# A change to a kernel

A Trainium2 kernel in raw Bass. Each change is traced through the code before it is run; then its result is given, and at the end why.

## The inputs

From the reference program:

~~~python
D_MODEL = 1024
BATCH = 1
SEQ = 256
DEPTH = 2
N_MEM = 256
EPS = 1e-6
A_WIDTH = 512
CONV_WIDTH = 3
POOL_WINDOWS = (2, 4, 8, 16)
POOL_GROUP = 128
B_WIDTH = 512
C_HEADS = 8
C_LATENT = 128
C_HEAD_DIM = 64
IDX_HEADS = 8
IDX_DIM = 64
DSA_TOPK_MAX = 256
Q_BLOCK = 128
REL_BUCKETS = 32
REL_MAX_DIST = 128
D_HEADS = 4
D_KEY = 128
D_VAL = 128
CHUNK = 64
X_HEADS = 4
X_HEAD_DIM = 256
N_KEYS = 128
N_EXPERTS = 16384
PEER_HEADS = 8
PEER_QDIM = 256
PEER_HALF = 128
PEER_TOPK = 16
PEER_BLOCK = 128
EVEN_SPLITS = (512, 512, 512, 512)
ODD_SPLITS = (1024, 128, 512, 64, 8, 512, 512, 512, 512)
EVEN_IN = 2048
ODD_IN = 3784
MIX_WIDTH = 1024
BLOCK = 128
MLA_HEADS = 8
MLA_Q_LORA = 256
MLA_KV_LORA = 128
MLA_NOPE = 64
MLA_ROPE = 32
MLA_V = 64
ROPE_BASE = 10000.0
DIL_HEADS = 8
DIL_HEAD_DIM = 64
DIL_PATTERNS = ((128, 1), (512, 4), (2048, 16))
SWA_Q_HEADS = 16
SWA_KV_HEADS = 2
SWA_HEAD_DIM = 64
SWA_WINDOW = 128
D_FF = -(-8 * D_MODEL // (3 * 256)) * 256
N_ODD = DEPTH // 2
def setup_inputs(seed=0):
    out = dict(first_inputs(seed))
    for name, value in second_inputs(seed + 1).items():
        if name != "x":
            out[name + "_2"] = value
    return out
def setup_inputs(seed=0):
    import zlib
    import numpy as np
    out = dict(_drawn_inputs(seed))
    spreads = {}
    factors = {'even_pool_scale': 2.901,
     'odd_kv_norm': 8.0,
     'odd_hg_norm': 6.684,
     'mem_norm': 5.988,
     'xattn_norm': 7.456,
     'peer_norm': 4.487,
     'e_q_norm_2': 7.498,
     'e_kv_norm_2': 4.002,
     'ffn_norm_2': 2.745,
     'o_sinks_2': 3.558}
    for name, (base, spread) in spreads.items():
        noise = np.random.default_rng([zlib.crc32(name.encode()), seed]).standard_normal(out[name].shape)
        drawn = base * np.exp(spread * noise) if base else spread * noise
        out[name] = __import__('jax').numpy.asarray(drawn.astype(out[name].dtype))
    for name, factor in factors.items():
        out[name] = (out[name] * factor).astype(out[name].dtype)
    return out
~~~

## The kernel

This version passes the check below. Parts that the changes do not touch are left out, as marked.

~~~python
from contextlib import ExitStack
import concourse.bass as bass
from concourse import mybir
import numpy as np
P = 128
T = 256
NT = T // P
D = 1024
DC = D // P
EPS = 1e-6
BLK = 1024
SLOTS = 2
NBUF = 4
BANKS = 4
ALL_BANKS = 8
FAR = -3.0e38
GONE = -3.3e38
NEG = -1.0e30
N_KEYS = 128
KTOP = 16
PH = 8
DSA_TOPK = 64
D_FF = 2816
FC = D_FF // P
LEVELS = (1, 2, 4, 8, 16, 32, 64, 128)
# ... lines 26 to 28 left out
ALU = mybir.AluOpType
ACT = mybir.ActivationFunctionType
AX = mybir.AxisListType
VECS = [("mix_norm", 16), ("xattn_norm", 16), ("peer_norm", 16), ("mem_norm", 8), ("final_norm", 8),
# ... lines 33 to 39 left out
NVEC = _n
CST = {"ident": 0, "ones": 128, "iota": 256}
NCST = 384
NORMS = [("mix0", DC, "mix_norm", 0), ("mem", DC, "mem_norm", 0), ("x0", DC, "xattn_norm", 0),
# ... lines 44 to 47 left out
NORM_NO = {n[0]: i for i, n in enumerate(NORMS)}
ADDS = {"mix0": "even_out", "x0": "x0o", "peer0": None, "mix1": "odd_out", "x1": "x1o", "peer1": None,
        "mix2": "e_out", "ffn0": "ffn0d", "mix3": "o_out", "ffn1": "ffn1d"}
def attention_items(kind):
    heads = {"x0": 4, "x1": 4, "dsa": 8, "mla": 16, "swa": 16}[kind]
    return [(h, tt) for h in range(heads) for tt in range(NT)]
ATT_LAG_PT, ATT_LAG_O = 2, 5
DEEP = 4
def plan_groups():
    groups, blocks = [], []
    def g(key, reader):
        groups.append((key, reader))
    def lin(name, n, reader, per=1):
        for m in range(n):
            g((name, m), reader)
            for b in range(per):
                blocks.append(((name, m, b), (name, m)))
    def att(kind, reader):
        items = attention_items(kind)
        for i in range(len(items) + ATT_LAG_O):
            if i < len(items):
                g((kind, "S", i), reader)
            if 0 <= i - ATT_LAG_PT < len(items):
                g((kind, "PT", i - ATT_LAG_PT), "act")
            if 0 <= i - ATT_LAG_O < len(items):
                g((kind, "O", i - ATT_LAG_O), "dve")
        for tt in range(NT):
            for half in range(2):
                g((kind, "OT", tt, half), "both")
    def norm(name):
        g(("norm", name), "act")
    def keys_values(l):
        x = f"x{l}"
        lin(x + "k", 8, "act")
        if l == 0:
            norm(x)
        for hh in range(2):
            for tt in range(NT):
                g((x + "v", hh, tt), "act")
            for kp in range(4):
                blocks.append(((x + "v", hh, kp), (x + "v", hh, NT - 1)))
    def cross(l):
        x = f"x{l}"
        if l == 0:
            keys_values(0)
        else:
            norm(x)
        lin(x + "q", 8, "act")
        att(x, "act")
        lin(x + "o", 8, "dve")
# ... lines 98 to 106 left out
                for f in range(2):
                    g((p + "s", tt, b, f), "act")
        if l == 0:
            keys_values(1)
        for tt in range(NT):
            g((p + "slotT", tt), "act")
        for q in range(T // 4):
            g((p + "G", q), "act")
        for n in range(N_KEYS):
            g((p + "U", n), "act")
            blocks.append(((p + "u", n), (p + "U", n)))
            blocks.append(((p + "v", n), ("peer", l, n)))
    norm("mix0")
    for m in range(16):
        g(("even_in", m), "act")
        blocks.append((("even_in", m, 0), ("even_in", m)))
        if m == 7:
            norm("mem")
    blocks.append((("pool",), ("pool", 3)))
    for j in range(4):
        g(("pool", j), "both")
    lin("even_out", 8, "dve")
    cross(0)
    peer(0)
    norm("mix1")
# ... lines 132 to 136 left out
    for tt in range(NT):
# ... lines 138 to 140 left out
    for tt in range(NT):
        g(("iw", tt), "dve")
    g(("ckvT",), "act")
    for tt in range(NT):
# ... lines 145 to 148 left out
        for half in range(2):
# ... lines 150 to 171 left out
    for tt in range(NT):
# ... lines 173 to 184 left out
    for tt in range(NT):
# ... lines 186 to 188 left out
    def ffn(l):
        norm(f"ffn{l}")
        for m in range(FC):
            g((f"ffn{l}gu", m, 0), "act")
            g((f"ffn{l}gu", m, 1), "dve")
            for b in range(2):
                blocks.append(((f"ffn{l}gu", m, b), (f"ffn{l}gu", m, b)))
        lin(f"ffn{l}d", 8, "dve", per=3)
# ... lines 197 to 200 left out
    for tt in range(NT):
# ... lines 202 to 209 left out
def build_stacks(nc, x, mem, vecs, cst, w_stream, iw_w, sinks, rel_bias, c_cnt, c_neg, c_masks, c_bucket,
                 c_rope, c_dil, c_swa, out):
    groups, blocks = plan_groups()
    NO = {key: n for n, (key, _) in enumerate(groups)}
    BNO = {key: n for n, (key, _) in enumerate(blocks)}
    reader = ["dve" if r == "both" else r for _, r in groups]
    both_no = {key: n for n, key in enumerate(key for key, r in groups if r == "both")}
    assert len(NO) == len(groups) and len(BNO) == len(blocks)
    seen, rank = {"act": 0, "dve": 0}, []
    for r in reader:
        seen[r] += 1
        rank.append(seen[r])
    bank_of, before, holder, turn = [], [], {}, 0
    for n, (key, _) in enumerate(groups):
        looped = key[0] in ("peer0G", "peer0U", "peer1G", "peer1U")
        turn = key[1] % BANKS if looped else 0 if groups[n - 1][0][0] in ("peer0U", "peer1U") else turn
        bank_of.append(turn)
        before.append(holder.get(turn))
        holder[turn] = n
        turn = (turn + 1) % ALL_BANKS
    with ExitStack() as ctx:
        def sb(name, shape, dt=F32):
            return ctx.enter_context(nc.sbuf_tensor(name, shape, dt))
        def sem(name):
            return ctx.enter_context(nc.semaphore(name))
        def stage(*wanted):
            with ExitStack() as scope:
                held = [scope.enter_context(nc.sbuf_tensor(name, [P] + list(shape), dt)) for name, shape, dt in wanted]
                return [t[tuple([slice(None)] * (len(w[1]) + 1))] for t, w in zip(held, wanted)]
        AR = 32768 - DC * T
        h = stage(("h_before", [AR], F32), ("h", [DC, T], F32))[1]
        (gates,) = stage(("gates", [N_KEYS, T], F32))
        (h_back,) = stage(("h_back", [DC, T], F32))
        MEM0, ATT0 = AR - 2 * DC * T, AR - 2 * DC * T - 9344
        _, memH, memL = stage(("mem_before", [MEM0], F32), ("memH", [DC, T], F32R), ("memL", [DC, T], F32R))
        _, att_L, att_P, att_PT, att_O, att_OTH, att_OTL = stage(
            ("att_before", [ATT0], F32), ("att_L", [DEEP, 258], F32), ("att_P", [DEEP, 258], F32),
            ("att_PT", [DEEP, 256], F32), ("att_O", [2, 1024], F32), ("att_OTH", [8, 256], F32R),
            ("att_OTL", [8, 256], F32R))
        ev_pv, ev_u, ev_c, ev_b, ev_cu, ev_z, ev_s0, ev_s1, ev_s2, ev_s3, ev_pool, ev_cnt, ycat, poolH, poolL, \
            ycatH, ycatL, mem_raw = stage(
                ("ev_pv", [4, 272], F32), ("ev_u", [4, 256], F32), ("ev_c", [4, 256], F32), ("ev_b", [4, 256], F32),
                ("ev_cu", [4, 258], F32), ("ev_z", [4, 256], F32), ("ev_s0", [4, 272], F32), ("ev_s1", [4, 272], F32),
                ("ev_s2", [4, 272], F32), ("ev_s3", [4, 272], F32), ("ev_pool", [4, 256], F32),
                ("ev_cnt", [4, 256], F32), ("ycat", [4, 256], F32), ("poolH", [4, 256], F32R),
# ... lines 255 to 282 left out
                ("ml_kB", [4, 256], F32), ("ml_vB", [2, 512], F32),
                ("ml_nH", [3, 256], F32R), ("ml_nL", [3, 256], F32R), ("ml_q", [8, 256], F32),
                ("ml_k", [8, 256], F32), ("ml_vA", [2, 512], F32), ("ml_rope", [2, 256], F32),
                ("ml_t", [2, 256], F32), ("ml_neg", [2, 256], F32), ("ml_dil", [16, 256], F32),
                ("ml_nf", [3, 256], F32))
        sw_q, sw_k, sw_v, sw_bias = stage(("sw_q", [8, 256], F32), ("sw_k", [256], F32), ("sw_v", [2, 128], F32),
                                          ("sw_bias", [32, 256], F32))
        ff_s, ff_f, ff_aH, ff_aL = stage(("ff_s", [2, 256], F32), ("ff_f", [2, 256], F32),
                                         ("ff_aH", [FC, 256], F32R), ("ff_aL", [FC, 256], F32R))
        sb("arena", [P, 32768])
        (sq,) = stage(("sq", [DC, T], F32))
        (onehot,) = stage(("onehot", [16, P], F32))
        gact, wf, wgtH, wgtL = stage(("gact", [2, T], F32), ("wf", [2, T], F32), ("wgtH", [2, T], F32R),
                                     ("wgtL", [2, T], F32R))
        sb("shared", [P, DC * T])
        hnH, hnL = sb("hnH", [P, DC, T], F32R), sb("hnL", [P, DC, T], F32R)
        ring = sb("ring", [P, SLOTS, 2 * BLK])
        wH, wL = sb("wH", [P, NBUF, BLK], F32R), sb("wL", [P, NBUF, BLK], F32R)
        root_sb = sb("root", [P, T])
        eps = sb("eps", [P, 1])
        vec = sb("vec", [P, NVEC])
        con = sb("con", [P, NCST])
        iww = sb("iww", [P, DC, 8])
        snk = sb("snk", [P, 16])
        rb = sb("rb", [32, 8])
# ... lines 308 to 310 left out
        psum = [ctx.enter_context(nc.psum_tensor(f"bank{i}", [P, 512], F32)) for i in range(ALL_BANKS)]
        psacc = psum[BANKS:]
        relb_dram = nc.dram_tensor("relb_rows", [P, 8, 512], F32, kind="Internal").ap()
        h_dram = nc.dram_tensor("h_parked", [2, P, DC, T], F32, kind="Internal").ap()
        x1k_dram = nc.dram_tensor("x1k_parked", [P, 8, T], F32, kind="Internal").ap()
        x1v_dram = nc.dram_tensor("x1v_parked", [P, 2, 1024], F32, kind="Internal").ap()
        FULL = slice(None)
        hn, memn, pr_q, wgt = (hnH, hnL), (memH, memL), (pr_qH, pr_qL), (wgtH, wgtL)
        ident, ones, iota = con[:, 0:128], con[:, 128:256], con[:, 256:384]
        def V(name, c):
            return vec[:, VOFF[name] + c:VOFF[name] + c + 1]
        def spread(ap, axis, n):
            u = ap.unsqueeze(axis)
            shape = list(u.shape)
            shape[axis] = n
            return u.broadcast_to(shape)
        group_done = sem("group_done")
        read_by = {"act": sem("read_by_act"), "dve": sem("read_by_dve")}
        bank_high = sem("bank_high")
        slot_in = [sem(f"slot_in{i}") for i in range(SLOTS)]
        w_high, w_low = sem("w_high"), sem("w_low")
        v_done = sem("v_done")
        values, highs = sem("values"), sem("highs")
        sq_done, hn_done, h_ready = sem("sq_done"), sem("hn_done"), sem("h_ready")
        chain_v, chain_a = sem("chain_v"), sem("chain_a")
        x_in, mem_in, con_in, cst_in, cnt_in, odd_in_s, rb_in, ml_in, sw_in = [
            sem(n) for n in ("x_in", "mem_in", "tables_in", "small_weights_in", "cnt_in", "odd_consts_in", "relb_in", "mla_consts_in",
                             "swa_bias_in")]
        h_parked, h_back_in, kv_back_in = [sem(n) for n in ("h_parked", "h_back_in", "x1_kv_back_in")]
        kv_parked = [sem(f"x1_kv_parked{i}") for i in range(2)]
        zero_done, ev_y, pooled = sem("zero_done"), sem("ev_y"), sem("pooled")
        att_logits, att_probs = sem("att_logits"), sem("att_probs")
        tops, exps, picks = sem("tops"), sem("exps"), sem("picks")
        onehots, weighted, wgt_high, wgt_low = [sem(n) for n in ("onehots", "weighted", "wgt_high", "wgt_low")]
        rows_out = sem("relb_rows_out")
        lb_max, lb_exp = sem("lb_max"), sem("lb_exp")
        hg_sig, hg_ln, hg_diff, hg_exp, hg_prod = [sem(n) for n in ("hg_sig", "hg_ln", "hg_diff", "hg_exp", "hg_prod")]
        ho_sq_s, silu_s, hg_y = sem("ho_squares"), sem("hg_silu"), sem("hg_y")
        ckv_sq_s, ckvn_s, rel_used = sem("ckv_sq"), sem("ckvn"), sem("rel_used")
        cq_sq_s, mla_n, mla_qk, ff_low = sem("cq_sq"), sem("mla_normed"), sem("mla_qk"), sem("ff_low")
        eps_set, sink_set = sem("eps_set"), sem("sink_set")
        out_done = sem("out_done")
        def freed_by(b):
            return blocks[b][1]
        def last_read(b):
            key = freed_by(b)
            return NO[(f"peer{key[1]}U", min(key[2] + 1, N_KEYS - 1))] if key[0] == "peer" else NO[key]
        def split_high(eng, b, i=None):
            eng.wait_ge(slot_in[b // 2 % SLOTS], 16 * (b // 4 + 1) if i is None else i * 32 + 16 * (b // 4 + 1))
            if b >= NBUF:
                key = freed_by(b - NBUF if i is None else b - NBUF + 8)
                back = 0 if i is None else i * 4 - 4
                if key[0] == "peer":
                    eng.wait_ge(v_done, back + (key[1] * N_KEYS + key[2] + 1))
                else:
                    eng.wait_ge(group_done, back + (NO[key] + 1))
            eng.activation(wH[:, b % NBUF, :], raw(b), ACT.Copy).then_inc(w_high, 1)
        pools = [range(BNO[(f"peer{l}q", 8, 0)], BNO[(f"peer{l}u", 0)] + NBUF) for l in range(2)]
        def split_low(eng, b, i=None):
            if i is None and any(b in (r.start, r.stop) for r in pools):
                eng.wait_ge(w_low, b)
            eng.wait_ge(w_high, b + 1 if i is None else i * 8 + (b + 1))
            eng.tensor_tensor(wL[:, b % NBUF, :], raw(b), wH[:, b % NBUF, :].bitcast(F32),
                              ALU.subtract).then_inc(w_low, 1)
        def raw(b):
            return ring[:, b // 2 % SLOTS, b % 2 * BLK:(b % 2 + 1) * BLK]
        fed = {}
        def feed(eng, n):
            if id(eng) not in fed:
                return
            nxt, split, own = fed[id(eng)]
            while nxt < len(blocks) and (nxt < NBUF or last_read(nxt - NBUF) < n):
                if own(nxt):
                    split(eng, nxt)
                nxt += 1
            fed[id(eng)][0] = nxt
        def read_of(eng, key):
            n = NO[key]
            feed(eng, n)
            eng.wait_ge(read_by[reader[n]], rank[n])
        def filled(eng, key):
            feed(eng, NO[key])
            eng.wait_ge(group_done, NO[key] + 1)
            return psum[bank_of[NO[key]]]
        att_base, probs_base, _b, _q = {}, {}, 0, 0
# ... lines 396 to 399 left out
        def att_span(kind, tt):
            return T if kind in ("x0", "x1") else (tt + 1) * P
        ATT_SCALE = {"x0": 256 ** -0.5, "x1": 256 ** -0.5, "dsa": 128 ** -0.5, "swa": 64 ** -0.5}
        def att_scale(kind, hd):
            if kind == "mla":
                return 96 ** -0.5 if hd < 8 else 64 ** -0.5
            return ATT_SCALE[kind]
        def att_bias(kind, hd, tt):
            if kind == "dsa":
                return od_relb[:, tt * 8 + hd, :]
            if kind == "mla":
                return ml_neg[:, tt, :] if hd < 8 else ml_dil[:, (hd - 8) * 2 + tt, :]
            return sw_bias[:, hd * 2 + tt, :]
        ATT_V = {"x0": 256, "x1": 256, "dsa": 128, "mla": 64, "swa": 64}
        def probs_done(eng, kind, j):
            if kind in ("x0", "x1"):
                read_of(eng, (kind, "S", j))
            else:
                feed(eng, NO[(kind, "S", j)])
                eng.wait_ge(att_probs, probs_base[kind] + j + 1)
        def added(eng, name, c=DC - 1):
            if name in ("peer0", "peer1"):
                feed(eng, NO[(name + "U", N_KEYS - 1)] + 1)
                eng.wait_ge(h_ready, DC * int(name[4]) + c + 1)
            else:
                read_of(eng, (ADDS[name], c))
        block = ctx.enter_context(nc.Block())
        @block.sync
        def _(sp):
            npairs = len(blocks) // 2
            assert npairs % SLOTS == 0
            sp.dma_start(h, x).then_inc(x_in, 16)
            sp.dma_start(con[:, :], cst).then_inc(con_in, 16)
            sp.dma_start(vec[:, :], vecs).then_inc(con_in, 16)
            for p in range(SLOTS):
                sp.dma_start(ring[:, p, :], w_stream[p]).then_inc(slot_in[p], 16)
# ... lines 436 to 440 left out
            for c in range(0, DC, 2):
                sp.wait_ge(hn_done, DC * NORM_NO["final2"] + c + 2)
                sp.dma_start(out[:, c:c + 2, :], sq[:, c:c + 2, :]).then_inc(out_done, 16)
            sp.wait_ge(out_done, 16 * DC // 2)
        @block.gpsimd
        def _(pool):
# ... lines 447 to 454 left out
            def park(l):
                pool.wait_ge(read_by["dve"], rank[NO[(f"x{l}o", DC - 1)]])
                pool.dma_start(h_dram[l], h).then_inc(h_parked, 16)
                fed[id(pool)] = [pools[l].start, split_low, lambda b: b in pools[l]]
# ... lines 459 to 472 left out
                pool.wait_ge(h_parked, 16 * (l + 1))
                pool.wait_ge(weighted, l * N_KEYS + DC)
                pool.dma_start(h_back, h_dram[l]).then_inc(h_back_in, 16)
            park(0)
            added(pool, "peer0")
# ... lines 478 to 491 left out
            for tt in range(NT):
                src = bass.AP(tensor=relb_dram.tensor, offset=T - 1 - tt * P, ap=[[8 * 512 - 1, P], [512, 8], [1, T]])
                pool.dma_start(od_relb[:, tt * 8:(tt + 1) * 8, :], src).then_inc(rb_in, 16)
            pool.wait_ge(group_done, NO[("dsa", "OT", NT - 1, 1)] + 1)
            for buf in kv_parked:
                pool.wait_ge(buf, 16 * 6)
# ... lines 498 to 507 left out
        def _(pe):
            at = [0]
            stands = [0]
            def bank(key):
                n = NO[key]
                assert n == at[0], (key, n, at[0])
                at[0] += 1
                reused(n)
                return psum[bank_of[n]]
            def reused(n):
                if before[n] is not None:
                    pe.wait_ge(read_by[reader[before[n]]], rank[before[n]])
            def w(key):
                b = BNO[key]
                if b >= stands[0]:
                    stands[0] = b + 1
                    pe.wait_ge(w_low, b + 1)
                return wH[:, b % NBUF, :], wL[:, b % NBUF, :]
            def product(dst, left, right, start, stop):
                (lh, ll), (rh, rl) = left, right
                pe.matmul(dst, lh, rh, start=start, stop=False, skip_group_check=True)
                pe.matmul(dst, lh, rl, start=False, stop=False, skip_group_check=True)
                return pe.matmul(dst, ll, rh, start=False, stop=stop, skip_group_check=True)
            def both(pair, *ix):
                return pair[0][ix], pair[1][ix]
            def norm(name, parts, ready, base):
                ps = bank(name)
                for c, part in enumerate(parts):
                    pe.wait_ge(ready, base + c + 1)
                    last = pe.matmul(ps[:, 0:T], ones, part, start=(c == 0), stop=(c == len(parts) - 1))
                last.then_inc(group_done, 1)
            def rms(name):
                i = NORM_NO[name]
                norm(("norm", name), [sq[:, c, :] for c in range(DC)], sq_done, DC * i)
            def normed(name, c):
                pe.wait_ge(hn_done, DC * NORM_NO[name] + c + 1)
            def lin(name, ms, src, nk=DC, per=1, width=P, rows=T, first=None):
                for m in ms:
                    ps = bank((name, m))
                    for k in range(nk):
                        blk = w((name, m, k // 8))
                        if first is not None and m == ms[0]:
                            first(k)
                        last = product(ps[0:width, 0:T], both(blk, FULL, slice(k % 8 * width, (k % 8 + 1) * width)),
                                       both(src, FULL, k), k == 0, k == nk - 1)
                    last.then_inc(group_done, 1)
            def token_major(keys, wkeys, src, cols=512):
                for tt, key in enumerate(keys):
                    ps = bank(key)
                    for k in range(DC):
                        per = DC // len(wkeys)
                        rhs = both(w(wkeys[k // per]), FULL, slice(k % per * cols, (k % per + 1) * cols))
                        last = product(ps[:, 0:cols], both(src, FULL, k, slice(tt * P, (tt + 1) * P)), rhs,
                                       k == 0, k == DC - 1)
                    last.then_inc(group_done, 1)
# ... lines 563 to 602 left out
            def keys_values(l):
                x = f"x{l}"
                lin(x + "k", range(8), memn)
                if l == 0:
                    rms(x)
                for hh in range(2):
                    token_major([(x + "v", hh, tt) for tt in range(NT)], [(x + "v", hh, kp) for kp in range(4)], memn)
            def cross(l):
                x = f"x{l}"
                if l == 0:
                    normed("mem", DC - 1)
                    keys_values(0)
                else:
                    rms(x)
                lin(x + "q", range(8), hn, first=lambda k: normed(x, k))
                if l:
                    pe.wait_ge(kv_back_in, 32)
                read_of(pe, (x + "q", 7))
                attention(x, lambda hd: [x_q[:, 2 * hd + c, :] for c in range(2)],
                          lambda hd: [x_k[:, 2 * hd + c, :] for c in range(2)],
                          lambda hd, s: x_v[:, s, hd * 256:(hd + 1) * 256])
                read_of(pe, (x, "OT", NT - 1, 1))
                lin(x + "o", range(8), (att_OTH, att_OTL))
            def peer(l):
# ... lines 627 to 650 left out
                def tokens(i):
                    for b in range(BANKS):
# ... lines 653 to 655 left out
                        else:
                            pe.wait_ge(read_by["act"], i * BANKS + (rank[n0] + b - BANKS))
                        pe.wait_ge(onehots, i * BANKS + (l * T // 4 + b + 1))
                        for j in range(4):
                            k = (4 * b + j) % 8
# ... lines 661 to 668 left out
                def first(i, j):
                    n = u0 + j
                    if isinstance(i, int):
                        reused(n)
                    else:
                        pe.wait_ge(read_by["act"], i * 4 + (rank[u0] + j - BANKS))
                    pe.wait_ge(w_low, i * 8 + (b0 + 2 * j + 1))
                    blk = both((wH, wL), FULL, (b0 + 2 * j) % NBUF)
                    for k in range(DC):
                        last = product(psum[bank_of[n]][:, 0:T], both(blk, FULL, slice(k * P, (k + 1) * P)),
                                       both(hn, FULL, k), k == 0, k == DC - 1)
                    last.then_inc(group_done, 1)
                def second(i, j):
                    pe.wait_ge(wgt_low, i * 4 + (l * N_KEYS + j + 1))
                    pe.wait_ge(w_low, i * 8 + (b0 + 2 * j + 2))
                    blk = both((wH, wL), FULL, (b0 + 2 * j + 1) % NBUF)
                    for c in range(DC):
                        last = product(psacc[c // 2][:, (c % 2) * T:(c % 2 + 1) * T],
                                       both(blk, FULL, slice(c * P, (c + 1) * P)), both(wgt, FULL, j % 2),
                                       isinstance(i, int) and (i, j) == (0, 0) and c % 2 == 0, False)
                    last.then_inc(v_done, 1)
                first(0, 0)
                for j in range(1, 4):
                    first(0, j)
                    second(0, j - 1)
                with pe.Fori(1, N_KEYS // 4) as i:
                    for j in range(4):
                        first(i, j)
                        second(i, j - 1)
                second(N_KEYS // 4 - 1, 3)
                at[0] += N_KEYS
                stands[0] = b0 + 2 * N_KEYS
            def ffn(l):
                f = f"ffn{l}"
                rms(f)
                for m in range(FC):
                    for s in range(2):
                        ps = bank((f + "gu", m, s))
                        blk = w((f + "gu", m, s))
                        for k in range(DC):
                            if m == 0 and s == 0:
                                normed(f, k)
                            last = product(ps[:, 0:T], both(blk, FULL, slice(k * P, (k + 1) * P)), both(hn, FULL, k),
                                           k == 0, k == DC - 1)
                        last.then_inc(group_done, 1)
                pe.wait_ge(ff_low, FC * (l + 1))
                lin(f + "d", range(8), (ff_aH, ff_aL), nk=FC)
# ... lines 716 to 720 left out
            for j in range(4):
                ps = bank(("pool", j))
                pe.wait_ge(pooled, j + 1)
                product(ps[:, 0:T], both(w(("pool",)), FULL, slice(j * P, (j + 1) * P)),
                        both((poolH, poolL), FULL, j), True, True).then_inc(group_done, 1)
            read_of(pe, ("pool", 3))
            pe.wait_ge(ev_y, 4)
# ... lines 728 to 835 left out
            def half_rows(buf, c, lo):
                return buf[64 * lo:64 * lo + 64, c, :]
# ... lines 838 to 856 left out
        def _(act):
            links, reads, splits = [0], [0], [0]
            fed[id(act)] = [0, split_high, lambda b: True]
            def link(ins):
                links[0] += 1
                ins.then_inc(chain_a, 1)
                act.wait_ge(chain_a, links[0])
            def take(key):
                assert reader[NO[key]] == "act" and rank[NO[key]] == reads[0] + 1, key
                reads[0] += 1
                return filled(act, key)
            def root(key, n):
                ps = take(key)
                act.activation(root_sb[:, :], ps[:, 0:T], ACT.Sqrt, bias=eps[:, :],
                               scale=1.0 / n).then_inc(read_by["act"], 1)
            def high(dst, src, key=None):
                if key:
                    read_of(act, key)
                else:
                    splits[0] += 1
                    act.wait_ge(values, splits[0])
                act.activation(dst, src, ACT.Copy).then_inc(highs, 1)
            def high_of(key, dst, scale=1.0, src=lambda ps: ps[:, 0:T]):
                ps = filled(act, key)
                act.activation(dst, src(ps), ACT.Copy, scale=scale).then_inc(bank_high, 1)
            def squares(name):
                i = NORM_NO[name]
                src = mem_raw if name == "mem" else h
                for c in range(DC):
                    if name == "mem":
                        act.wait_ge(mem_in, 16)
                    elif name == "mix0":
                        act.wait_ge(x_in, 16)
                    elif name == "mix2":
                        act.wait_ge(hn_done, DC * NORM_NO["final"] + c + 1)
                    else:
                        adds = {"final": "peer1", "final2": "ffn1"}.get(name)
                        order = list(ADDS)
                        added(act, adds or order[order.index(name) - 1], c)
                    if i and c == 0:
                        act.wait_ge(hn_done, DC * i)
                    act.activation(sq[:, c, :], src[:, c, :], ACT.Square).then_inc(sq_done, 1)
                root(("norm", name), D)
                if name not in ("final", "final2"):
                    for c in range(DC):
                        high((memH if name == "mem" else hnH)[:, c, :], sq[:, c, :])
            def copy(key, dst, rows=P, cols=T):
                ps = take(key)
                act.activation(dst, ps[0:rows, 0:cols], ACT.Copy).then_inc(read_by["act"], 1)
            def attention(kind):
                items = attention_items(kind)
                base = att_base[kind]
                for i in range(len(items) + ATT_LAG_O):
                    if i < len(items):
# ... lines 911 to 917 left out
                        if i >= DEEP:
                            act.wait_ge(group_done, NO[(kind, "PT", i - DEEP)] + 1)
                        if i >= 8:
                            read_of(act, (kind, "O", i - 8))
# ... lines 922 to 930 left out
                    if 0 <= j < len(items):
# ... lines 932 to 934 left out
                        if j >= DEEP:
                            act.wait_ge(group_done, NO[(kind, "O", j - DEEP)] + 1)
                        act.activation(att_PT[:, j % DEEP, 0:span], ps[:, 0:span], ACT.Copy).then_inc(read_by["act"], 1)
                for tt in range(NT):
                    for half in range(2):
                        high_of((kind, "OT", tt, half), att_OTH[:, half * 4:half * 4 + 4, tt * P:(tt + 1) * P],
                                src=lambda ps: ps[:, :].rearrange("p (a b) -> p a b", a=4))
            def cross(l):
                x = f"x{l}"
                if l == 0:
                    for m in range(8):
                        copy((x + "k", m), x_k[:, m, :])
                    squares(x)
                    for hh in range(2):
                        for tt in range(NT):
                            copy((x + "v", hh, tt), x_v[:, tt, hh * 512:(hh + 1) * 512], cols=512)
                else:
                    squares(x)
                for m in range(8):
                    copy((x + "q", m), x_q[:, m, :])
                attention(x)
            def peer(l):
# ... lines 957 to 978 left out
                for tt in range(NT):
                    ps = take((p + "slotT", tt))
                    act.activation(slotT[:, :, tt * P:(tt + 1) * P], ps[:, 0:3 * P].rearrange("p (a b) -> p a b", a=3),
                                   ACT.Copy).then_inc(read_by["act"], 1)
                n0 = NO[(p + "G", 0)]
                act.wait_ge(h_parked, 16 * (l + 1))
                for buf in kv_parked:
                    act.wait_ge(buf, 16 * 6)
                with act.Fori(0, T // 16) as i:
                    for b in range(BANKS):
                        act.wait_ge(group_done, i * BANKS + (n0 + b + 1))
                        act.activation(gates[:, :, bass.ds(i * 16 + 4 * b, 4)],
                                       psum[bank_of[n0 + b]][:, :].rearrange("p (t n) -> p n t", t=4),
                                       ACT.Copy).then_inc(read_by["act"], 1)
                reads[0] += T // 4
                u0, b0 = NO[(p + "U", 0)], BNO[(p + "u", 0)]
                feed(act, u0)
                assert fed[id(act)][0] == b0 + 4
                def row(i, j, v, u):
                    at = i * 4
                    act.wait_ge(group_done, at + (u0 + j + 1))
                    if not isinstance(i, int) or at + j >= 2:
                        act.wait_ge(weighted, at + (l * N_KEYS + j - 1))
                    act.activation(gact[:, j % 2, :], psum[bank_of[u0 + j]][:, 0:T],
                                   ACT.Gelu_apprx_tanh).then_inc(read_by["act"], 1)
                    act.wait_ge(weighted, at + (l * N_KEYS + j + 1))
                    if not isinstance(i, int) or at + j >= 2:
                        act.wait_ge(v_done, at + (l * N_KEYS + j - 1))
                    act.activation(wgtH[:, j % 2, :], wf[:, j % 2, :], ACT.Copy).then_inc(wgt_high, 1)
                    for b, wanted in ((b0 + 2 * j + 3, v), (b0 + 2 * j + 4, u)):
                        if wanted and isinstance(i, int):
                            split_high(act, b + 8 * i)
                        elif wanted:
                            split_high(act, b, i)
                for j in range(4):
                    row(0, j, j >= 1, True)
                with act.Fori(1, N_KEYS // 4 - 1) as i:
                    for j in range(4):
                        row(i, j, True, True)
                for j in range(4):
                    row(N_KEYS // 4 - 1, j, j < 3, j < 2)
                reads[0] += N_KEYS
                fed[id(act)][0] = b0 + 2 * N_KEYS
            def ffn(l):
                f = f"ffn{l}"
                squares(f)
                for m in range(FC):
                    ps = take((f + "gu", m, 0))
                    if m >= 2:
                        read_of(act, (f + "gu", m - 2, 1))
                    act.activation(ff_s[:, m % 2, :], ps[:, 0:T], ACT.Silu).then_inc(read_by["act"], 1)
                    if m:
                        high(ff_aH[:, m - 1, :], ff_f[:, (m - 1) % 2, :], (f + "gu", m - 1, 1))
                high(ff_aH[:, FC - 1, :], ff_f[:, (FC - 1) % 2, :], (f + "gu", FC - 1, 1))
            act.wait_ge(eps_set, 1)
            squares("mix0")
# ... lines 1035 to 1074 left out
            ps = take(("relb",))
            act.activation(od_rows[0:8, :], ps[0:8, :], ACT.Copy).then_inc(read_by["act"], 1)
            act.wait_ge(hg_prod, 1)
            act.activation(hg_f, hg_f, ACT.Ln).then_inc(hg_ln, 1)
# ... lines 1079 to 1132 left out
        def _(dve):
            links, reads, splits = [0], [0], [0]
            fed[id(dve)] = [0, split_low, lambda b: not any(b in r for r in pools)]
            def link(ins):
                links[0] += 1
                ins.then_inc(chain_v, 1)
                dve.wait_ge(chain_v, links[0])
            def take(key):
                assert reader[NO[key]] == "dve" and rank[NO[key]] == reads[0] + 1, key
                reads[0] += 1
                return filled(dve, key)
            def root(key):
                read_of(dve, key)
                link(dve.reciprocal(root_sb[:, :], root_sb[:, :]))
            def low(dst, src, part):
                splits[0] += 1
                dve.wait_ge(highs, splits[0])
                return dve.tensor_tensor(dst, src, part.bitcast(F32), ALU.subtract)
            def low_of(key, dst, part, src=lambda ps: ps[:, 0:T]):
                ps = take(key)
                dve.wait_ge(bank_high, both_no[key] + 1)
                dve.tensor_tensor(dst, src(ps), part.bitcast(F32), ALU.subtract).then_inc(read_by["dve"], 1)
            def rms(name):
                _, _, gain, col = NORMS[NORM_NO[name]]
                src = mem_raw if name == "mem" else h
                dst = h if name == "final" else sq
                H, L = (memH, memL) if name == "mem" else hn
                whole = name in ("final", "final2")
                root(("norm", name))
                for c in range(DC + 1):
                    if c < DC:
                        dve.scalar_tensor_tensor(dst[:, c, :], src[:, c, :], V(gain, col + c), root_sb[:, :],
                                                 ALU.mult, ALU.mult).then_inc(hn_done if whole else values, 1)
                    if c and not whole:
                        low(L[:, c - 1, :], sq[:, c - 1, :], H[:, c - 1, :]).then_inc(hn_done, 1)
            def add(name):
                for m in range(DC):
                    ps = take((ADDS[name], m))
                    dve.tensor_tensor(h[:, m, :], h[:, m, :], ps[:, 0:T], ALU.add).then_inc(read_by["dve"], 1)
            def attention(kind):
# ... lines 1173 to 1175 left out
                for i in range(len(items) + ATT_LAG_O):
                    if i < len(items):
# ... lines 1178 to 1189 left out
                        else:
                            ps = take((kind, "S", i))
                            L = att_L[:, i % DEEP, :]
                            dve.scalar_tensor_tensor(L[:, 0:span], ps[:, 0:span], scale,
                                                     att_bias(kind, hd, tt)[:, 0:span], ALU.mult,
                                                     ALU.add).then_inc(read_by["dve"], 1)
                            ext = span
                            if kind == "swa":
# ... lines 1198 to 1218 left out
            def peer(l):
# ... lines 1220 to 1281 left out
                def rows(i):
                    for b in range(4):
                        if not isinstance(i, int) or b >= 2:
                            dve.wait_ge(group_done, i * 4 + (n0 + b - 1))
                        for j in range(4):
                            k = (4 * b + j) % 8
                            tok = i * 16 + (4 * b + j)
                            dve.tensor_scalar(onehot[:, k, :], iota, slotT[:, 2, bass.ds(tok, 1)], None, ALU.is_equal)
                            last = dve.tensor_scalar(onehot[:, 8 + k, :], iota, slotT[:, 1, bass.ds(tok, 1)],
                                                     slotT[:, 0, bass.ds(tok, 1)], ALU.is_equal, ALU.mult)
                        last.then_inc(onehots, 1)
# ... lines 1293 to 1298 left out
                def row(i, j, v, u):
                    dve.wait_ge(read_by["act"], i * 4 + (rank[u0] + j))
                    row_no = i * 4 + j
                    dve.tensor_tensor(wf[:, j % 2, :].unsqueeze(1), gact[:, j % 2, :].unsqueeze(1),
                                      gates[:, bass.ds(row_no, 1), :], ALU.mult).then_inc(weighted, 1)
                    dve.wait_ge(wgt_high, i * 4 + (l * N_KEYS + j + 1))
                    dve.tensor_tensor(wgtL[:, j % 2, :], wf[:, j % 2, :], wgtH[:, j % 2, :].bitcast(F32),
                                      ALU.subtract).then_inc(wgt_low, 1)
                    for b, wanted in ((b0 + 2 * j + 3, v), (b0 + 2 * j + 4, u)):
                        if wanted and isinstance(i, int):
                            split_low(dve, b + 8 * i)
                        elif wanted:
                            split_low(dve, b, i)
                dve.wait_ge(w_low, b0 + NBUF)
                for j in range(4):
                    row(0, j, j >= 1, True)
                with dve.Fori(1, N_KEYS // 4 - 1) as i:
                    for j in range(4):
                        row(i, j, True, True)
                for j in range(4):
                    row(N_KEYS // 4 - 1, j, j < 3, j < 2)
                fed[id(dve)][0] = b0 + 2 * N_KEYS
                dve.wait_ge(v_done, (l + 1) * N_KEYS)
                dve.wait_ge(h_back_in, 16 * (l + 1))
                for c in range(DC):
                    dve.tensor_tensor(h[:, c, :], h_back[:, c, :], psacc[c // 2][:, (c % 2) * T:(c % 2 + 1) * T],
                                      ALU.add).then_inc(h_ready, 1)
            def cross(l):
                x = f"x{l}"
                rms(x)
                attention(x)
                add(x)
            def ffn(l):
                f = f"ffn{l}"
                rms(f)
                for m in range(FC):
                    read_of(dve, (f + "gu", m, 0))
                    ps = take((f + "gu", m, 1))
                    if m >= 2:
                        dve.wait_ge(ff_low, l * FC + m - 1)
                    dve.tensor_tensor(ff_f[:, m % 2, :], ff_s[:, m % 2, :], ps[:, 0:T],
                                      ALU.mult).then_inc(read_by["dve"], 1)
                    if m:
                        low(ff_aL[:, m - 1, :], ff_f[:, (m - 1) % 2, :], ff_aH[:, m - 1, :]).then_inc(ff_low, 1)
                low(ff_aL[:, FC - 1, :], ff_f[:, (FC - 1) % 2, :], ff_aH[:, FC - 1, :]).then_inc(ff_low, 1)
                add(f)
# ... lines 1345 to 1406 left out
            dve.tensor_scalar(hg_k, hg_f.rearrange("p (a b) -> p a b", a=4), -1.0, 1.0, ALU.mult,
                              ALU.add).then_inc(hg_prod, 1)
            for tt in range(NT):
                for hd in range(8):
# ... lines 1411 to 1415 left out
                    else:
                        dve.scalar_tensor_tensor(od_sc[:, tt, :], od_rel[:, i % 2, :], od_iw[:, tt, hd:hd + 1],
                                                 od_sc[:, tt, :], ALU.mult, ALU.add).then_inc(rel_used, 1)
                    dve.wait_ge(rel_used, i + 1)
            link(dve.tensor_tensor(od_sc, od_sc, od_neg, ALU.add))
# ... lines 1421 to 1426 left out
            def keep_level(li, lv):
                mask = spread(hg_mask[:, li, :].bitcast(U32), 1, 4)
                for half in range(2):
                    ps = take(("level", lv, half))
                    dve.copy_predicated(hg_S[:, half * 4:half * 4 + 4, :], mask,
                                        ps[:, :].rearrange("p (a b) -> p a b", a=4)).then_inc(read_by["dve"], 1)
            def eight_more():
                for tt in range(NT):
                    last = dve.max(small[:, 64 + 8 * tt:72 + 8 * tt], od_sc[:, tt, :])
                link(last)
                for tt in range(NT):
                    last = dve.match_replace(od_sc[:, tt, :], small[:, 64 + 8 * tt:72 + 8 * tt], od_sc[:, tt, :], GONE)
                link(last)
# ... lines 1440 to 1443 left out
                    def halves(buf, odd):
                        return buf.rearrange("p (n o s) -> p n o s", o=2, s=s)[:, :, odd, :]
# ... lines 1446 to 1465 left out
            QX = hg_QL[0][:, 0:512].rearrange("p (h s) -> p h s", s=P)
            KX = hg_KL[0][:, 0:512].rearrange("p (h s) -> p h s", s=P)
# ... lines 1468 to 1560 left out
    def cut(wt, cols, width=P):
        part = wt[:, cols]
        return part.reshape(-1, P, part.shape[1]).transpose(1, 0, 2).reshape(P, -1)
    def chunk(wt, m):
        return cut(wt, slice(m * P, (m + 1) * P))
# ... lines 1566 to 1578 left out
    groups, blocks = plan_groups()
    out = np.zeros((len(blocks), P, BLK), np.float32)
    for n, (key, _) in enumerate(blocks):
# ... lines 1582 to 1656 left out
def kernel(**inputs):
# ... lines 1658 to 1660 left out
    def columns(v):
        return np.ascontiguousarray(v).reshape(-1, P).T
    def feature_major(v):
        return np.ascontiguousarray(v.reshape(T, DC, P).transpose(2, 1, 0))
# ... lines 1665 to 1674 left out
    for name, v in arrays.items():
        v = np.ascontiguousarray(v)
        sent["in_" + name] = v
        aps[name] = nc.dram_tensor("in_" + name, v.shape, mybir.dt.from_np(v.dtype), kind="ExternalInput").ap()
    aps["out"] = nc.dram_tensor("out_0", (P, DC, T), F32, kind="ExternalOutput").ap()
# ... lines 1680 to 1684 left out
~~~

## The check

Each version is built for the chip and then run in the instruction-level simulator with its race detector on. The run must end, and the outputs must be finite and agree with the reference within bounds. A version can fail by a data race, a semaphore race, a deadlock, NaN or inf, wrong values, a read of memory that it has not written, or a refusal by the build. The simulator fills memory that was never written with NaN and refuses most reads of bytes that still belong to an earlier tile.

## Change 1, to the kernel above

~~~diff
--- before.py
+++ after.py
@@ -116,6 +116,8 @@
             g((p + "U", n), "act")
             blocks.append(((p + "u", n), (p + "U", n)))
             blocks.append(((p + "v", n), ("peer", l, n)))
+        for c in range(DC):
+            g((p + "turned", c), "dve")
     norm("mix0")
     for m in range(16):
         g(("even_in", m), "act")
@@ -222,7 +224,8 @@
     bank_of, before, holder, turn = [], [], {}, 0
     for n, (key, _) in enumerate(groups):
         looped = key[0] in ("peer0G", "peer0U", "peer1G", "peer1U")
-        turn = key[1] % BANKS if looped else 0 if groups[n - 1][0][0] in ("peer0U", "peer1U") else turn
+        looped = looped or key[0] in ("peer0turned", "peer1turned")
+        turn = key[1] % BANKS if looped else 0 if groups[n - 1][0][0] in ("peer0turned", "peer1turned") else turn
         bank_of.append(turn)
         before.append(holder.get(turn))
         holder[turn] = n
@@ -239,7 +242,7 @@
         AR = 32768 - DC * T
         h = stage(("h_before", [AR], F32), ("h", [DC, T], F32))[1]
         (gates,) = stage(("gates", [N_KEYS, T], F32))
-        (h_back,) = stage(("h_back", [DC, T], F32))
+        h_back, sums = stage(("h_back", [DC, T], F32), ("sums", [NT, D], F32))
         MEM0, ATT0 = AR - 2 * DC * T, AR - 2 * DC * T - 9344
         _, memH, memL = stage(("mem_before", [MEM0], F32), ("memH", [DC, T], F32R), ("memL", [DC, T], F32R))
         _, att_L, att_P, att_PT, att_O, att_OTH, att_OTL = stage(
@@ -331,7 +334,7 @@
         w_high, w_low = sem("w_high"), sem("w_low")
         v_done = sem("v_done")
         values, highs = sem("values"), sem("highs")
-        sq_done, hn_done, h_ready = sem("sq_done"), sem("hn_done"), sem("h_ready")
+        sq_done, hn_done = sem("sq_done"), sem("hn_done")
         chain_v, chain_a = sem("chain_v"), sem("chain_a")
         x_in, mem_in, con_in, cst_in, cnt_in, odd_in_s, rb_in, ml_in, sw_in = [
             sem(n) for n in ("x_in", "mem_in", "tables_in", "small_weights_in", "cnt_in", "odd_consts_in", "relb_in", "mla_consts_in",
@@ -341,6 +344,7 @@
         zero_done, ev_y, pooled = sem("zero_done"), sem("ev_y"), sem("pooled")
         att_logits, att_probs = sem("att_logits"), sem("att_probs")
         tops, exps, picks = sem("tops"), sem("exps"), sem("picks")
+        act_sums, dve_sums = sem("act_sums"), sem("dve_sums")
         onehots, weighted, wgt_high, wgt_low = [sem(n) for n in ("onehots", "weighted", "wgt_high", "wgt_low")]
         rows_out = sem("relb_rows_out")
         lb_max, lb_exp = sem("lb_max"), sem("lb_exp")
@@ -419,8 +423,7 @@
                 eng.wait_ge(att_probs, probs_base[kind] + j + 1)
         def added(eng, name, c=DC - 1):
             if name in ("peer0", "peer1"):
-                feed(eng, NO[(name + "U", N_KEYS - 1)] + 1)
-                eng.wait_ge(h_ready, DC * int(name[4]) + c + 1)
+                read_of(eng, (name + "turned", c))
             else:
                 read_of(eng, (ADDS[name], c))
         block = ctx.enter_context(nc.Block())
@@ -682,10 +685,12 @@
                     pe.wait_ge(wgt_low, i * 4 + (l * N_KEYS + j + 1))
                     pe.wait_ge(w_low, i * 8 + (b0 + 2 * j + 2))
                     blk = both((wH, wL), FULL, (b0 + 2 * j + 1) % NBUF)
-                    for c in range(DC):
-                        last = product(psacc[c // 2][:, (c % 2) * T:(c % 2 + 1) * T],
-                                       both(blk, FULL, slice(c * P, (c + 1) * P)), both(wgt, FULL, j % 2),
-                                       isinstance(i, int) and (i, j) == (0, 0) and c % 2 == 0, False)
+                    for tt in range(NT):
+                        for half in range(2):
+                            last = product(psacc[2 * tt + half][:, :],
+                                           both(wgt, FULL, j % 2, slice(tt * P, (tt + 1) * P)),
+                                           both(blk, FULL, slice(half * 512, (half + 1) * 512)),
+                                           isinstance(i, int) and (i, j) == (0, 0), False)
                     last.then_inc(v_done, 1)
                 first(0, 0)
                 for j in range(1, 4):
@@ -698,6 +703,14 @@
                 second(N_KEYS // 4 - 1, 3)
                 at[0] += N_KEYS
                 stands[0] = b0 + 2 * N_KEYS
+                for half in range(2):
+                    for by in (act_sums, dve_sums):
+                        pe.wait_ge(by, 2 * l + half + 1)
+                    for c in range(4 * half, 4 * half + 4):
+                        ps = bank((p + "turned", c))
+                        for tt in range(NT):
+                            last = pe.transpose(ps[:, tt * P:(tt + 1) * P], sums[:, tt, c * P:(c + 1) * P], ident)
+                        last.then_inc(group_done, 1)
             def ffn(l):
                 f = f"ffn{l}"
                 rms(f)
@@ -1019,6 +1032,10 @@
                     row(N_KEYS // 4 - 1, j, j < 3, j < 2)
                 reads[0] += N_KEYS
                 fed[id(act)][0] = b0 + 2 * N_KEYS
+                act.wait_ge(v_done, (l + 1) * N_KEYS)
+                for half in range(2):
+                    act.activation(sums[:, 0, half * 512:(half + 1) * 512], psacc[half][:, :],
+                                   ACT.Copy).then_inc(act_sums, 1)
             def ffn(l):
                 f = f"ffn{l}"
                 squares(f)
@@ -1319,10 +1336,12 @@
                     row(N_KEYS // 4 - 1, j, j < 3, j < 2)
                 fed[id(dve)][0] = b0 + 2 * N_KEYS
                 dve.wait_ge(v_done, (l + 1) * N_KEYS)
+                for half in range(2):
+                    dve.tensor_copy(sums[:, 1, half * 512:(half + 1) * 512], psacc[2 + half][:, :]).then_inc(dve_sums, 1)
                 dve.wait_ge(h_back_in, 16 * (l + 1))
                 for c in range(DC):
-                    dve.tensor_tensor(h[:, c, :], h_back[:, c, :], psacc[c // 2][:, (c % 2) * T:(c % 2 + 1) * T],
-                                      ALU.add).then_inc(h_ready, 1)
+                    ps = take((p + "turned", c))
+                    dve.tensor_tensor(h[:, c, :], h_back[:, c, :], ps[:, 0:T], ALU.add).then_inc(read_by["dve"], 1)
             def cross(l):
                 x = f"x{l}"
                 rms(x)
~~~

### Trace

1. Hunks in order.
- `plan_groups`: eight groups `(p + "turned", c)`, reader dve, after the U loop; no new blocks.
- Bank choice: turned groups take bank `c % 4`; the group after them restarts at 0.
- `stage`: `sums` [2, 1024] F32 placed after `h_back`.
- Semaphores: `h_ready` goes; `act_sums` and `dve_sums` come.
- `added`: peer names now use `read_of(turned, c)`.
- PE `second`: operands swapped, output [tokens, 512] in `psacc[2*tt+half]`.
- PE tail: transposes of `sums` into turned banks.
- ACT tail: copies psacc 0 and 1 to `sums[:, 0]`.
- DVE tail: copies psacc 2 and 3 to `sums[:, 1]`, then adds from the turned banks.

2. Arithmetic of `second`. The left operand is `both(wgt, FULL, j % 2, slice(tt * P, (tt + 1) * P))`: 128 experts by 128 tokens. The right is `blk` columns `half*512..`: 128 experts by 512 features. TensorE computes lhsT.T @ rhs, so the result is tokens by features, 512 fp32, exactly one bank. Both operands are F32R pairs, and the three terms of `product` are symmetric under the swap (high-high, high-low, low-high). The values are the transpose of the old ones.

3. Do the start flags clear something live? In `second(0, 0)` each (tt, half) opens its own bank with `start=True` on the first of three matmuls, and every other call passes False. In the loop, `i` is not an int; `second(i, -1)` gives False. The last call has (31, 3), also False. The Trainium skill's PSUM page says a start clears the written bits of the whole bank over the touched quadrants; each bank holds one group only, so nothing else loses bits. `last.then_inc(v_done, 1)` sits on tt=1, half=1, and matmuls complete in program order, so one increment covers all twelve.

4. Banks 4 to 7 before the loop: the old code also wrote all four in `second(0, 0)`, after the same `wgt_low` wait. Row 0 of ACT and DVE comes after their earlier reads on those queues, and that chain leads to `wgt_low`. The set of banks and the moment are unchanged.

5. Turned banks. Turned 0..3 take banks 0..3, whose holders are U124..U127, so `reused` waits for those ACT reads. Turned 4 takes bank 0 with holder turned 0 and waits for its DVE read. `bank` asserts `n == at[0]`; `at[0] += N_KEYS` precedes the loop, so turned 0 is u0+128 and matches. The next group gets bank 0, holder turned 4. Later groups in banks 4..7 have holders from before the peer loop: could they overwrite psacc unread? PE itself waits for both sums semaphores at `2*l + 2` before turned 4, so both engines have finished all psacc reads. Closed by `pe.wait_ge(by, 2 * l + half + 1)`.

6. Counts: l=0 needs 1 then 2, l=1 needs 3 then 4; each engine increments its own semaphore twice per layer, in order. The count matches, with one incrementing engine per semaphore.

7. Bank collisions. ACT reads banks 4 and 5, DVE banks 6 and 7, both after `v_done` reaches (l+1)*128, when PE has ended accumulation. PE then transposes into banks 0..3 while ACT may read bank 5 and DVE bank 7. Once DVE reads turned 0 in bank 0, PE can write banks 1..3, or bank 0 only after that read. No shared bank.

8. Does `sums` overlap live bytes? `h_back` is floats 0..2047 of the arena, `sums` 2048..4095, which are `gates` rows 8 to 15. Gates rows are read by DVE in `row`; row 127's `v_done` follows `wgt_low`, which follows all `weighted` multiplies. So the gates reads end before either writer of `sums`. The h_back DMA touches rows 0..7 only, after `weighted` reaches `l * N_KEYS + DC`. `h` lies at 30720 and up. No clash.

9. When may the arena be reused? `added(pool, "peer0")` now waits for turned 7's DVE read, which follows all transposes and adds. Next-layer PE work follows the transposes in order. For l=1, `sums` is rewritten only after that layer's gates are built and consumed. DMAs in left-out lines cannot be judged.

10. Transposes. `sums[:, tt, c*P:(c+1)*P]` is [128 tokens, 128 features], F32, to `ps[:, tt*P:(tt+1)*P]`, F32, with F32 `ident`. Result: feature by token, matching `h[:, c, :]`. Columns 512 onward are in half 1, c=4..7, matching the waits. Two transposes in one bank: the second clears only bits, and the PSUM page calls packed transposes fine because nothing accumulates. All 256 columns read are written.

11. Does feeding deadlock? DVE's `take(turned 0)` calls `feed` with n=u0+128. `fed` stands at b0+256; blocks b0+252..255 have last reads u0+126, then u0+127 three times, all below n, so DVE issues four `split_low`, waiting for `w_high` of b0+256..259. ACT supplies these in `squares` through `added`, whose `read_of` feeds before it waits. ACT has already issued its sums copies, and DVE its own before the feed. ACT's conditions are U126, U127 and v_done 127, 128, all met. Block b0+260 waits on a reader beyond the turned groups, so feeding stops. No cycle; the ring loads depend on earlier splits only.

12. Is `root_sb`/`sq` use disturbed? `squares` writes `sq` over `onehot`, `gact` and the wgt staging; turned 0's read implies `v_done` complete, so those uses have ended. DVE reads of h in `rms` come after the norm, which needs all eight `sq_done`, each needing the matching add complete.

13. DVE ranks: `take` asserts consecutive ranks; G and U are ACT's, and turned are the next DVE groups. Pool's feed with n up to u0+135 owns only blocks up to b0+3, already passed. Any remaining `h_ready` use in left-out lines cannot be seen; the shown uses are all replaced.

14. Legality: ACT and DVE read PSUM fp32 into SBUF fp32, one PSUM tensor input each; the add has one PSUM and one SBUF input.

15. Weighing: no fault was found. The riskiest access is the later reuse of banks 4..7, whose `before` does not name the psacc reads; the PE waits on `act_sums` and `dve_sums` close it. The feed in DVE's first `take` is next, closed by ACT feeding before waiting. The forecast is a pass.

Verdict before the run: it passes the check (chance of passing: 90 in 100).

### Result

The version passed the check. It also gave the right result on a Trainium2 chip.

## Why change 1 passed

A near version failed with a data race:

~~~text
RaceCondition: Single-core race (core 0)
WRITE(sq) without proper synchronization with prior op READ(sums) which is PE instruction #6997, but this WRITE is only synchronized with PE instructions through #6996.
Prior Instruction I-3118 :  PE Matmult wait:S[read_by_act]>=268 out=[dt.float32@bank1_set:[[512, 128], [1, 128]]] in=[dt.float32@con_set:[[384, 128], [1, 128]], dt.float32@sums_set+128:[[2048, 128], [1, 128]]] start_tensor_calc=True stop_tensor_calc=True is_transpose=True tile_size=(128, 128) tile_position=(0, 0) 
[cut]
~~~

From that version to this one:

~~~diff
--- before.py
+++ after.py
@@ -243,5 +243,5 @@
         h = stage(("h_before", [AR], F32), ("h", [DC, T], F32))[1]
         (gates,) = stage(("gates", [N_KEYS, T], F32))
-        (h_back,) = stage(("h_back", [DC, T], F32))
+        h_back, sums = stage(("h_back", [DC, T], F32), ("sums", [NT, D], F32))
         MEM0, ATT0 = AR - 2 * DC * T, AR - 2 * DC * T - 9344
         _, memH, memL = stage(("mem_before", [MEM0], F32), ("memH", [DC, T], F32R), ("memL", [DC, T], F32R))
@@ -296,5 +296,4 @@
         (sq,) = stage(("sq", [DC, T], F32))
         (onehot,) = stage(("onehot", [16, P], F32))
-        (sums,) = stage(("sums", [NT, D], F32))
         gact, wf, wgtH, wgtL = stage(("gact", [2, T], F32), ("wf", [2, T], F32), ("wgtH", [2, T], F32R),
                                      ("wgtL", [2, T], F32R))
~~~

The placement of `sums` was the easiest thing to get wrong. In the passing version `stage(("h_back", [DC, T], F32), ("sums", [NT, D], F32))` puts it at arena floats 2048 to 4095. Those are `gates` rows 8 to 15, whose last multiplies are finished once `v_done` reaches `(l + 1) * N_KEYS`. `sq` lies in `shared`, a separate allocation.

The near version staged `sums` alone, at the base it shares with `sq`. There `squares` writes `sq[:, 0, :]`, floats 0 to 255, once `added` has seen `turned` 0 read. Those floats are `sums[:, 0, 0:256]`, the source of the transposes for c = 0 and c = 1. The wait covers c = 0 only. The message names exactly this pair: a write of `sq` against the Matmult into bank1 reading `sums_set+128`, which is c = 1, tt = 0, instruction #6997, while the write is ordered only through #6996.

The deciding rule comes from code and message together: a per-chunk wait orders a write only with the reads of that chunk and of the chunks before it, and chunks of 128 columns do not line up with chunks of 256. With `sums` in the arena the same wait is enough, since `sq` holds none of its bytes. The near version on the chip: not run.

The trace in hindsight. Step 8 decided it: it places `sums` at floats 2048 to 4095, over `gates` rows 8 to 15 (2048 / 256 = 8), and shows those reads end first. Step 12 looked at `sq` against the staging buffers, but never said that `sq` and `sums` lie in different allocations, which is what the near version breaks; so the riskiest access named in step 15 was another one. The recount of step 11 holds: blocks b0+252 to b0+255 have last reads u0+126, then u0+127 three times. Step 9 rested on left-out DMAs and step 13 on left-out uses of `h_ready`; the pass settles both for this build and run.

To carry over. When a staged buffer is added and later writes are ordered by a per-chunk wait, list every buffer on the same bytes and check that the bytes each chunk's write covers were read by instructions that the chunk's wait includes.
